# A change to a kernel

A Trainium2 kernel in Tile. Each change is traced through the code before it is run; then its result is given, and at the end why.

## The inputs

From the reference program:

~~~python
D_MODEL = 1024
BATCH = 1
SEQ = 512
DEPTH = 2
N_A = DEPTH // 2
N_B = DEPTH - N_A
MEM_LEN = 256
MEM_HEADS = 4
MEM_HEAD_DIM = D_MODEL // 8
MEM_WIDTH = MEM_HEADS * MEM_HEAD_DIM
CONV_DIM = D_MODEL
CONV_WIDTH = 3
FOX_HEADS = 8
FOX_HEAD_DIM = D_MODEL // FOX_HEADS
FOX_WIDTH = FOX_HEADS * FOX_HEAD_DIM
D_FF = ((8 * D_MODEL // 3 + 255) // 256) * 256
Q_BLOCK = 128
RMS_EPS = 1e-6
NEG_INF = float(np.finfo(np.float32).min)
kernel_name = 'yoco_shortconv_fox_macaron_memory'
_drawn_inputs = setup_inputs
def setup_inputs(seed: int = 0) -> dict:
    key = jax.random.key(seed)
    ks = jax.random.split(key, 20)
    f32 = jnp.float32
    def w(k, shape, fan_in):
        return jax.random.normal(k, shape, f32) * (fan_in ** -0.5)
    def gain(k, shape):
        return 1.0 + 0.02 * jax.random.normal(k, shape, f32)
    a_in_cols = 3 * CONV_DIM + MEM_WIDTH
    b_in_cols = FOX_WIDTH + MEM_WIDTH
    return {
        'x': jax.random.normal(ks[0], (BATCH, SEQ, D_MODEL), f32),
        'mem': jax.random.normal(ks[1], (BATCH, MEM_LEN, D_MODEL), f32),
        'ffn_norm': gain(ks[2], (DEPTH, 2, D_MODEL)),
        'ffn_w_gate_up': w(ks[3], (DEPTH, 2, D_MODEL, 2 * D_FF), D_MODEL),
        'ffn_w_down': w(ks[4], (DEPTH, 2, D_FF, D_MODEL), D_FF),
        'mix_norm': gain(ks[5], (DEPTH, D_MODEL)),
        'mem_norm': gain(ks[6], (D_MODEL,)),
        'mem_w_kv': w(ks[7], (DEPTH, D_MODEL, 2 * MEM_WIDTH), D_MODEL),
        'a_w_in': w(ks[8], (N_A, D_MODEL, a_in_cols), D_MODEL),
        'a_conv_w': w(ks[9], (N_A, CONV_WIDTH, CONV_DIM), CONV_WIDTH),
        'a_w_out': w(ks[10], (N_A, CONV_DIM + MEM_WIDTH, D_MODEL), CONV_DIM + MEM_WIDTH),
        'kv_norm': gain(ks[11], (D_MODEL,)),
        'w_kvf': w(ks[12], (D_MODEL, 2 * FOX_WIDTH + FOX_HEADS), D_MODEL),
        'b_f': jax.random.uniform(ks[13], (FOX_HEADS,), f32, minval=1.0, maxval=6.0),
        'b_w_q': w(ks[14], (N_B, D_MODEL, b_in_cols), D_MODEL),
        'b_w_out': w(ks[15], (N_B, FOX_WIDTH + MEM_WIDTH, D_MODEL), FOX_WIDTH + MEM_WIDTH),
        'final_norm': gain(ks[16], (D_MODEL,)),
    }
def setup_inputs(seed=0):
    import zlib
    import numpy as np
    out = dict(_drawn_inputs(seed))
    spreads = {}
    factors = {'ffn_norm': 3.481, 'mem_norm': 8.0, 'kv_norm': 8.0, 'final_norm': 2.856}
    for name, (base, spread) in spreads.items():
        noise = np.random.default_rng([zlib.crc32(name.encode()), seed]).standard_normal(out[name].shape)
        drawn = base * np.exp(spread * noise) if base else spread * noise
        out[name] = __import__('jax').numpy.asarray(drawn.astype(out[name].dtype))
    for name, factor in factors.items():
        out[name] = (out[name] * factor).astype(out[name].dtype)
    return out
~~~

## The kernel

This version passes the check below. Parts that the changes do not touch are left out, as marked.

~~~python
# ... lines 1 to 4 stand in the diff
from concourse import mybir
from concourse._compat import with_exitstack
F32 = mybir.dt.float32
F32R = mybir.dt.float32r
AF = mybir.ActivationFunctionType
ALU = mybir.AluOpType
AX = mybir.AxisListType
PSUM = bass.MemoryType.PSUM
P = 128
T = 512
D = 1024
KD = D // P
FF = 2816
NF = FF // P
# ... lines 19 to 25 stand in the diff
TB = T // P
EPS = 1e-6
SCALE = P**-0.5
NEG = -(2.0**126)
# ... lines 30 to 40 stand in the diff
            self.units.append(({"ap": ap[:, at : at + w], "step": step}, None))
# ... lines 42 to 52 stand in the diff
        if q is None:
            ap, step = item["ap"], item["step"]
            w = ap.shape[1]
            item["raw"] = self.tile("wr")
            for a in range(0, w, step):
# ... lines 58 to 89 stand in the diff
        item, q = self.units[i]
        self.load_to(i + 1)
# ... lines 92 to 101 stand in the diff
            yield (
                self.nc.scalar.activation(hi[:, c], raw[:, c], AF.Copy),
                self.nc.vector.tensor_tensor(
# ... lines 105 to 110 stand in the diff
        while self.split < min(len(self.units), i + 1 + ahead):
# ... lines 112 to 118 stand in the diff
    nc = tc.nc
    cpool = ctx.enter_context(tc.tile_pool(name="cpool", bufs=1))
    wpool = ctx.enter_context(tc.tile_pool(name="wpool", bufs=2))
    spool = ctx.enter_context(tc.tile_pool(name="spool", bufs=1))
    small = ctx.enter_context(tc.tile_pool(name="small", bufs=4))
    ppool = ctx.enter_context(tc.tile_pool(name="ppool", bufs=1, space=PSUM))
    W = Weights(nc, wpool)
    count = [0]
# ... lines 127 to 133 stand in the diff
        return slot(tag, F32R), slot(tag, F32R)
    def keep(tile_):
        d = tc.dram_tile([P, T], F32, name=name("kept"))
        r = tile_.dtype == F32R
        nc.sync.dma_start(out=d, in_=tile_.bitcast(F32) if r else tile_)
        def back(tag="s"):
            t = slot(tag, tile_.dtype)
# ... lines 141 to 149 stand in the diff
    onesr, idr, maskr = (cpool.tile([P, P], F32R, name=s) for s in ("onesr", "idr", "maskr"))
    selr = cpool.tile([64, NH], F32R, name="selr")
# ... lines 152 to 160 stand in the diff
    def split_scaled(src, g, hi, lo):
        return nc.scalar.activation(hi, src, AF.Copy, scale=g), nc.vector.scalar_tensor_tensor(
            out=lo, in0=src, scalar=g, in1=hi.bitcast(F32), op0=ALU.mult, op1=ALU.subtract
        )
    class Stats:
        def __init__(self, n=T):
            self.n, self.ss, self.row, self.col = n, None, None, None
        def add(self, x, engine=nc.vector):
            sq = slot("t")
            i = nc.scalar.activation(sq, x, AF.Square)
            if self.ss is None:
                self.ss = sq
            else:
                engine.tensor_tensor(out=self.ss, in0=self.ss, in1=sq, op=ALU.add)
            return i
        def step1(self, c=None):
            c = c or slice(0, self.n)
            n = c.stop - c.start
            hi, lo = slot("t", F32R), slot("t", F32R)
            split(self.ss[:, c], hi[:, :n], lo[:, :n])
            tot = bank("aux")
            nc.tensor.matmul(tot[:, :n], onesr, hi[:, :n], start=True, stop=False)
            nc.tensor.matmul(tot[:, :n], onesr, lo[:, :n], start=False, stop=True)
            self.root = slot("t")
            nc.scalar.activation(self.root[:, :n], tot[:, :n], AF.Sqrt, bias=epst, scale=1.0 / D)
            self.row = small.tile([P, T], F32, tag="r", name=name("r"), bufs=2)
            for at in range(0, n, P):
                o = slice(at, at + P)
                nc.vector.reciprocal(self.row[:, o], self.root[:, o])
        def columns(self):
            nb = self.n // P
            ps = bank("aux")
            for b in range(nb):
                c = slice(b * P, (b + 1) * P)
                nc.tensor.transpose(ps[:, c], self.row[:, c], ident)
            self.col = small.tile([P, TB], F32, tag="rc", name=name("rc"))
            nc.scalar.activation(
                self.col[:, :nb], ps[:, : nb * P].rearrange("p (b c) -> p b c", c=P)[:, :, 0], AF.Copy
            )
    class Normed:
        def __init__(self, col):
            self.col, self.hi, self.lo = col, [None] * KD, [None] * KD
        def add(self, k, x):
            self.hi[k], self.lo[k] = parts()
            g = vec[:, self.col + k : self.col + k + 1]
            split_scaled(x, g, self.hi[k], self.lo[k])
    class Quad:
# ... lines 208 to 229 stand in the diff
            split(src, *q)
            self.of[n] = tuple(x[:, :H] for x in q)
            self.of[m] = tuple(x[:, H:] for x in q)
    class Quads:
        def __init__(self, col):
            self.col, self.x, self.quads = col, {}, [None] * KP
        def add(self, k, x):
            g = vec[:, self.col + k : self.col + k + 1]
            self.x[k] = slot("t")
            nc.scalar.activation(self.x[k], x, AF.Copy, scale=g)
            k %= KP
            if k in self.x and k + KP in self.x:
                self.quads[k] = Quad(self.x.pop(k), self.x.pop(k + KP))
# ... lines 243 to 253 stand in the diff
            for p in range(a + 1, b):
                pair(p)
            if i + 1 < len(GROUPS):
                pair(b)
# ... lines 258 to 271 stand in the diff
    plan_ffn(0)
    chunks(A["ain"])
    chunks(A["wout"][0])
    plan_ffn(1)
    plan_ffn(2)
    chunks(A["wqm"])
    chunks(A["wq"][:2])
    chunks(A["wout"][1, :2])
    chunks(A["wq"][2:])
    W.add(A["wf"], (KD * NH,))
    chunks(A["wv"])
    chunks(A["wk"])
    chunks(A["wout"][1, 2:])
    plan_ffn(3, last=True)
    X = [slot() for _ in range(KD)]
    M = [slot() for _ in range(KD // 2)]
    first = W.load()
    nc.sync.dma_start(out=vec, in_=A["vec"])
    for i, t in enumerate(M):
        if i % 2 == 0:
            next(first)
        k = slice(2 * i, 2 * i + 2)
        nc.sync.dma_start(out=t.rearrange("p (a m) -> p a m", m=ML), in_=A["memT"][:, k, :])
    nc.vector.memset(epst, EPS)
    zero = slot(dt=F32R)
    nc.vector.memset(zero.bitcast(F32), 0.0)
    warm = bank()
    for _ in range(10):
        nc.tensor.matmul(warm, zero[:, :P], zero, start=True, stop=True)
    def block(w, i):
        return w[0][:, i * P : (i + 1) * P], w[1][:, i * P : (i + 1) * P]
    def project(nd, n=T, mid=None):
        w = W.next()
        ps = bank()
        for k in range(KD):
            if mid and k == 2:
                mid()
            mm3(ps[:, :n], *block(w, k), nd.hi[k], nd.lo[k], k == 0, k == KD - 1)
        return ps
    def project_tokens(nd, nb, mid={}):
        ps = [bank() for _ in range(nb)]
        for half in range(4):
            if half in mid:
                mid[half]()
            wh, wl = W.next()
            for b in range(nb):
                c = slice(b * P, (b + 1) * P)
                for i in range(2):
# ... lines 320 to 405 stand in the diff
                    q.add(k, new[k])
                nst.add(new[k])
                if last:
                    last.add(k, new[k])
        def down(i):
            a, b = GROUPS[i]
            end = i == len(GROUPS) - 1
            for p in range(a, b):
                if p not in quad:
                    combine(p)
# ... lines 416 to 441 stand in the diff
                nc.vector.scalar_tensor_tensor(
                    out=y[:, c], in0=ps, scalar=0.5, in1=y[:, c], op0=ALU.mult, op1=ALU.add
                )
            last.finish((KP - 1, KD - 1), new, product, add)
        def pairs(p):
            pair(p)
            if not any(p == b for _, b in GROUPS) and p != GROUPS[-1][1] - 1:
                combine(p)
        order_ffn(pairs, down)
        return new, nst, nxt
    class OutProj:
        def __init__(self, x, y, nk, cols=None):
            self.x, self.y, self.nk, self.cols = x, y, nk, cols
            self.st, self.nxt = Stats(), [c() for c in cols or []]
            self.w, self.ps, self.done = {}, {}, [0] * KD
        def run(self, d, upto, ahead=Weights.SPLIT):
            per = KD // self.nk
            if d // per not in self.w:
                self.w[d // per] = W.next(ahead)
            if d not in self.ps:
                self.ps[d] = bank()
            for k in range(self.done[d], upto):
                wh, wl = block(self.w[d // per], d % per * self.nk + k)
                mm3(self.ps[d], wh, wl, *self.y[k], k == 0, k == self.nk - 1)
            self.done[d] = upto
        def finish(self):
            for d in range(KD):
                self.run(d, self.nk)
                k = d if self.nk == MH else BY_PAIRS[d]
                x = self.x[k]
                nc.vector.tensor_tensor(out=x, in0=x, in1=self.ps[d], op=ALU.add)
                if self.cols is not None:
                    for q in self.nxt:
                        q.add(k, x)
                    self.st.add(x)
            return self.st, self.nxt
    def scaled(ps, scalar, r):
        t = slot("t")
        nc.vector.scalar_tensor_tensor(
            out=t, in0=ps, scalar=scalar, in1=r, op0=ALU.mult, op1=ALU.mult
        )
        q = parts()
        split(t, *q)
        return q
    def col4(s):
        return small.tile([P, TB], F32, tag=s, name=name(s), bufs=4)
    def pipeline(n, lead, project_, scores, turn, values, fill):
        fill = list(fill)
        def ahead(i):
            if i < n:
                project_(i)
            elif fill:
# ... lines 494 to 512 left out
    def mem_heads(q, mk, mv, y):
        es, pts = {}, {}
        def scores(h):
            nm, sums, e, pair = col4("nm"), col4("su"), [], None
            for b in range(TB):
# ... lines 518 to 523 left out
                if b % 2:
                    nc.vector.tensor_reduce(
                        out=nm[:, b - 1 : b + 1], in_=ps.rearrange("p (a m) -> p a m", m=ML),
                        axis=AX.X, op=ALU.max, negate=True,
# ... lines 528 to 556 left out
    for k in range(KD):
        if k % 4 == 0:
            in_order(next(w0))
        if k % 2 == 0:
            both = parts()
        c = slice(k % 2 * ML, (k % 2 + 1) * ML)
        mn.hi[k], mn.lo[k] = both[0][:, c], both[1][:, c]
# ... lines 564 to 567 left out
    for _ in range(W.SPLIT):
        for pair in W.begin():
# ... lines 570 to 572 left out
    st, quads = Stats(), Quads(V_FFN)
# ... lines 574 to 584 left out
    for l in range(2):
        wait = []
        for h in range(MH):
            if l == 0 and h == 2:
                mem_stats()
            wait.append((h, project(mn, ML)))
# ... lines 591 to 599 left out
            for i, ps in wait:
                t, both = slot("t"), slot(dt=F32R)
# ... lines 602 to 609 left out
        for b, ps in enumerate(vs):
# ... lines 611 to 616 left out
    X, st, (nd,) = ffn(0, X, quads.quads, st, [lambda: Normed(V_MIX)])
    def queries(q, nd, st):
        wait = []
        def project_(h):
            wait.append((h, project(nd, mid=st.step1 if h == 1 else None)))
            if h:
                for i, ps in wait:
                    q[i] = scaled(ps, SCALE, st.row)
                wait.clear()
# ... lines 626 to 633 left out
        nc.scalar.activation(acc, v, AF.Copy, scale=w[2])
# ... lines 635 to 643 left out
    q, ym, yt, early = {}, {}, [], []
    def conv_early():
        early.append(project(nd))
        if len(early) == 3:
            conv_channels(0, *early)
    pipeline(
        MH, 3, queries(q, nd, st), *mem_heads(q, *mem_back(0), ym), [conv_early] * 4
    )
    for ch in range(1, KD):
        pc = early[3] if ch == 1 else project(nd)
        conv_channels(ch, pc, project(nd), project(nd))
    OutProj(X, ym, MH).finish()
    st, (quads,) = OutProj(X, yt, KD, [lambda: Quads(V_FFN + 8)]).finish()
    X, st2, (quads,) = ffn(1, X, quads.quads, st, [lambda: Quads(V_FFN + 16)])
    X0 = [keep(x) for x in X]
    X, st, (nd,) = ffn(2, X, quads.quads, st2, [lambda: Normed(V_MIX + 8)])
    q, ym, Q, kvn = {}, {}, {}, Normed(V_KV)
    def fox_query():
        Q[len(Q)] = scaled(project(nd), SCALE, st.row)
    pipeline(MH, 3, queries(q, nd, st), *mem_heads(q, *mem_back(1), ym), [fox_query] * 4)
    for k in range(KD):
        kvn.add(k, X0[k]("t"))
    OutProj(X, ym, MH).finish()
    for _ in range(4):
        fox_query()
    st2.columns()
    rkv, rkvc = st2.row, st2.col
    wf = W.next()
    psf = bank("aux")
    for k in range(KD):
        m = slice(k * NH, (k + 1) * NH)
        mm3(psf[:NH, :], wf[0][:, m], wf[1][:, m], kvn.hi[k], kvn.lo[k], k == 0, k == KD - 1)
    z, e, w1, lw, dw, rw = (slot("t")[:NH, :] for _ in range(6))
    nc.vector.tensor_tensor(out=z, in0=psf[:NH, :], in1=rkv[:NH, :], op=ALU.mult)
    nc.vector.tensor_scalar(out=z, in0=z, scalar1=vec[:NH, V_BF : V_BF + 1], scalar2=None, op0=ALU.add)
    nc.vector.scalar_tensor_tensor(out=e, in0=z, scalar=-1.0, in1=z, op0=ALU.mult, op1=ALU.min)
    nc.scalar.activation(e, e, AF.Exp)
    nc.vector.tensor_scalar(out=w1, in0=e, scalar1=1.0, scalar2=None, op0=ALU.add)
    nc.scalar.activation(lw, w1, AF.Ln)
    nc.vector.reciprocal(rw, w1)
    nc.vector.scalar_tensor_tensor(out=dw, in0=w1, scalar=-1.0, in1=e, op0=ALU.add, op1=ALU.subtract)
    nc.vector.tensor_tensor(out=dw, in0=dw, in1=rw, op=ALU.mult)
    nc.vector.tensor_tensor(out=lw, in0=lw, in1=dw, op=ALU.subtract)
    nc.vector.scalar_tensor_tensor(out=z, in0=z, scalar=0.0, in1=lw, op0=ALU.min, op1=ALU.subtract)
    cT, cp = slot("t"), slot(dt=F32R)
    nc.vector.memset(cT[:32, :], 0.0)
    nc.vector.memset(e, 1.0)
    nc.vector.tensor_tensor_scan(out=cT[:NH, :], data0=e, data1=z, initial=0.0, op0=ALU.mult, op1=ALU.add)
    nc.scalar.activation(cp[:32, :], cT[:32, :], AF.Copy)
    nc.vector.tensor_tensor(
        out=cp[32:64, :], in0=cT[:32, :], in1=cp[:32, :].bitcast(F32), op=ALU.subtract
    )
# ... lines 696 to 704 stand in the diff
    for b in range(TB):
        nc.tensor.transpose(
            pq[:, b * NH : (b + 1) * NH], cT[:NH, b * P : (b + 1) * P], ident[:NH, :NH]
        )
    cq = small.tile([P, TB, NH], F32, tag="cq", name="cq", bufs=1)
    nc.scalar.activation(cq.rearrange("p b h -> p (b h)"), pq[:, : TB * NH], AF.Copy)
    nc.scalar.activation(idr, ident, AF.Copy)
    nc.scalar.activation(maskr, cst[:, C_MASK : C_MASK + P], AF.Copy)
    nc.scalar.activation(selr, cst[:64, C_SEL:], AF.Copy)
    project_values(1)
    yt, kk, vv, es, pts = {}, {}, {}, {}, {}
    S_AT = [(1, 0), (2, 0), (1, P), (0, 0)]
    P_AT = [(0, 0), (1, 0), (2, 0), (1, 3 * P)]
    WIDTH = [T, T, 2 * P]
    def keys(h):
        kk[h] = scaled(project(kvn), 1.0, rkv)
    def scores(h):
        pc = bank("aux")
# ... lines 723 to 725 left out
        ck = slot("t")
        nc.scalar.activation(ck, pc, AF.Copy)
        mx, nm, sums = col4("mx"), col4("nm"), col4("su")
        ps, t = [bank() for _ in range(3)], [slot("t") for _ in range(3)]
        es[h] = [None] * TB
        for blocks in ((3,), (0, 2), (1,)):
            at = []
            for b in blocks:
                i, o = S_AT[b]
                n, c = (b + 1) * P, slice(b * P, (b + 1) * P)
                s, es[h][b] = ps[i][:, o : o + n], t[i][:, o : o + n]
                mm3(s, Q[h][0][:, c], Q[h][1][:, c], kk[h][0][:, :n], kk[h][1][:, :n], True, False)
                nc.tensor.matmul(s[:, c], idr, maskr, start=False, stop=True)
                at.append((b, s, n))
            for b, s, n in at:
                nc.vector.tensor_tensor_reduce(
                    out=es[h][b], in0=s, in1=ck[:, :n], scale=1.0, scalar=-3.0e38, op0=ALU.subtract,
                    op1=ALU.max, accum_out=mx[:, b : b + 1],
                )
        nc.vector.tensor_tensor(out=mx, in0=mx, in1=cq[:, :, h], op=ALU.add)
        nc.vector.tensor_tensor(out=nm, in0=cq[:, :, h], in1=mx, op=ALU.subtract)
        for b, o in enumerate(es[h]):
            nc.scalar.activation(o, o, AF.Exp, bias=nm[:, b : b + 1], accum_out=sums[:, b : b + 1])
        normalise(es[h], sums)
    def turn(h):
        vv[h] = parts()
        for b in range(TB):
            c = slice(b * P, (b + 1) * P)
            v = V[h // 4 * TB + b][:, h % 4 * P : (h % 4 + 1) * P]
            nc.scalar.activation(vv[h][0][:, c], v, AF.Copy)
            nc.gpsimd.tensor_tensor(out=vv[h][1][:, c], in0=v, in1=vv[h][0][:, c].bitcast(F32), op=ALU.subtract)
        pt = [bank() for _ in range(3)]
        pts[h] = [parts() for _ in range(3)]
        for i in range(3):
            for b in range(TB):
                if P_AT[b][0] == i:
                    for q in range(b, TB):
                        at = P_AT[b][1] + (q - b) * P
# ... lines 764 to 768 left out
    def values(h):
        ps = bank()
        for b in range(TB):
            i, at = P_AT[b]
# ... lines 773 to 785 left out
    st, (quads,) = op.finish()
    class Last:
# ... lines 788 to 792 left out
        def small(self, s):
            return small.tile([P, 2], F32, tag=s, name=name(s), bufs=2)
        def gain(self, d, y, h):
            n = self.N
            nc.scalar.activation(
                self.xg[h][d // 2][:, d % 2 * n : (d % 2 + 1) * n], y[:, h * n : (h + 1) * n], AF.Copy,
                scale=vec[:, V_FIN + d : V_FIN + d + 1],
            )
        def add(self, d, y):
            for h in range(2):
                self.gain(d, y, h)
        def columns(self, tot, x, at, first=False, last=False):
# ... lines 805 to 809 left out
        def finish(self, ks, x, product, add):
            n = self.N
            cs = [slice(0, n), slice(n, T)]
            tot, sq, diag, row = [None] * 2, [None] * 2, [None] * 2, [None] * 2
# ... lines 814 to 821 left out
            def sums(h):
                for i in range(2):
                    self.columns(tot[h], sq[h], i * n, last=i == 1)
                root, r = self.small("root"), self.small("rinv")
                nc.scalar.activation(root, tot[h][:, :2], AF.Sqrt, bias=epst, scale=1.0 / D)
                nc.vector.reciprocal(r, root)
                diag[h] = slot("t")
                nc.vector.tensor_tensor(
                    out=diag[h][:, :n].rearrange("p (b c) -> p b c", c=P),
                    in0=ident.unsqueeze(1).to_broadcast([P, 2, P]),
                    in1=r.unsqueeze(2).to_broadcast([P, 2, P]),
                    op=ALU.mult,
                )
                for k in ks:
                    self.gain(k, x[k], h)
            def rows(h):
                rb = bank()
                nc.tensor.matmul(rb[:, :n], ones, diag[h][:, :n], start=True, stop=True)
                row[h] = slot("t")
                nc.scalar.activation(row[h][:, :n], rb[:, :n], AF.Copy)
            def results(h, engines):
                for i, engine in enumerate(engines):
                    o = slot("t").rearrange("p (a t) -> p a t", t=n)
                    engine.tensor_tensor(
                        out=o, in0=self.xg[h][i].rearrange("p (a t) -> p a t", t=n),
                        in1=row[h][:, :n].unsqueeze(1).to_broadcast([P, 2, n]), op=ALU.mult,
# ... lines 848 to 850 left out
            for h in range(2):
                for i in range(2):
                    ps = bank()
                    mid = {2: lambda h=h: before(h)} if i == 0 else {}
                    if h == 1 and i == 1:
                        mid = {0: lambda: sums(0)}
                    product(i, ps[:, :n], h, mid)
# ... lines 858 to 860 left out
            sums(1)
            rows(1)
            results(1, [v, v, v, g])
    ffn(3, X, quads.quads, st, [], last=Last())
def laid_out(a):
    f = np.float32
    def tiles(w):
        k, n = w.shape[-2] // P, w.shape[-1] // P
        v = w.reshape(*w.shape[:-2], k, P, n, P)
        return np.moveaxis(v, (-2, -3), (-4, -3))
    def pairs(t, per):
        n = t.shape[0]
        v = t.reshape(n // per, per, *t.shape[1:])
        return np.ascontiguousarray(np.moveaxis(v, 1, 2)).reshape(n // per, P, -1)
    def moving(w):
        n = w.shape[1] // T
        v = w.reshape(2, 4, P, n, T).transpose(3, 0, 2, 1, 4)
        return np.ascontiguousarray(v).reshape(2 * n, P, 4 * T)
    def cols(v):
        return np.asarray(v).reshape(-1, P).T
    g = {}
    g["xT"] = np.ascontiguousarray(a["x"][0].T.reshape(KD, P, T).transpose(1, 0, 2))
    g["memT"] = np.ascontiguousarray(a["mem"][0].T.reshape(KD, P, ML).transpose(1, 0, 2))
    gu = tiles(a["ffn_w_gate_up"].reshape(4, D, 2 * FF))
    gate, up = gu[:, :NF], gu[:, NF:]
# ... lines 886 to 897 stand in the diff
    g["mkv"] = np.stack(
        [np.concatenate([pairs(tiles(mkv[l][:, :T]), 2), moving(mkv[l][:, T:])]) for l in range(2)]
    )
    t = tiles(a["a_w_in"][0])
    order = [24, 25, 26, 27] + [i for c in range(KD) for i in (8 + c, 16 + c, c)]
    g["ain"] = pairs(t[order], 2)
    def outw(w):
        t = tiles(w)
        return np.concatenate([pairs(t[:, :, KD:], 4), pairs(t[BY_PAIRS][:, :, :KD], 2)])
    g["wout"] = np.stack([outw(a["a_w_out"][0]), outw(a["b_w_out"][0])])
    kvf = a["w_kvf"]
    g["wv"] = moving(kvf[:, D : 2 * D])
    g["wf"] = np.ascontiguousarray(kvf[:, 2 * D :].reshape(KD, P, NH).transpose(1, 0, 2)).reshape(P, -1)
    tk, tq = tiles(kvf[:, :D]), tiles(a["b_w_q"][0])
    g["wqm"] = pairs(tq[NH:], 2)
    g["wk"], g["wq"] = pairs(tk, 2), pairs(tq[:NH], 2)
    vec = np.zeros((P, NVEC), f)
    vec[:, V_FFN : V_FFN + 32] = cols(a["ffn_norm"])
# ... lines 916 to 919 left out
    vec[:, V_CONV : V_CONV + 24] = a["a_conv_w"][0].reshape(3, KD, P).transpose(2, 1, 0).reshape(P, 24)
    vec[:NH, V_BF] = a["b_f"]
    g["vec"] = vec
    cst = np.zeros((P, NCONST), f)
    cst[:, C_ID : C_ID + P] = np.eye(P)
    cst[:, C_ONE : C_ONE + P] = 1.0
    cst[:, C_MASK : C_MASK + P] = np.where(np.triu(np.ones((P, P)), 1) > 0, NEG, 0.0)
    cst[np.arange(NH), C_SEL + np.arange(NH)] = 1.0
    cst[32 + np.arange(NH), C_SEL + np.arange(NH)] = 1.0
    g["cst"] = cst
    return g
def kernel(**inputs):
    import concourse.bacc as bacc
    from concourse.bass_utils import run_bass_kernel_spmd
    given = laid_out({k: np.asarray(v) for k, v in inputs.items()})
    nc = bacc.Bacc("TRN2", target_bir_lowering=False, num_devices=1, dynamic_dma_scratch_size=2048)
    arrays, aps = {}, {}
    for k, v in given.items():
        v = np.ascontiguousarray(v)
        arrays[f"in_{k}"] = v
        aps[k] = nc.dram_tensor(
            f"in_{k}", v.shape, mybir.dt.from_np(v.dtype), kind="ExternalInput"
        ).ap()
    out = nc.dram_tensor("out_0", (P, KD, T), F32, kind="ExternalOutput").ap()
# ... lines 944 to 947 left out
    return np.ascontiguousarray(got.transpose(1, 0, 2).reshape(D, T).T)[None]
~~~

## The check

Each version is built for the chip and then run in the instruction-level simulator with its race detector on. The run must end, and the outputs must be finite and agree with the reference within bounds. A version can fail by a data race, a semaphore race, a deadlock, NaN or inf, wrong values, a read of memory that it has not written, or a refusal by the build. The simulator fills memory that was never written with NaN and refuses most reads of bytes that still belong to an earlier tile. Tile gives a tile its slot at its first write; tiles of one tag take their slots in the order in which the code first writes them, while other ready work may be reordered; a deadlock over slots is found when the kernel is built. The race detector takes semaphore waits and drains, with what follows from them, as order. Queue order serves between TensorE's matmuls and transposes, except in the row-tile case below; on another engine it does not order a compute instruction's write after an earlier compute instruction's read, whatever the distance. It also counts as data races, when nothing orders them, two engines on one PSUM bank and 32-partition quadrant, reads included; two matmuls from different row tiles of one tiling mode into one bank and quadrant; and two Pool instructions in which different Q7 cores both read or both write the same 16 partitions, the cores being counted from each operand's start partition. A wait on an engine's compute instruction covers its earlier compute instructions. Most reads of SBUF or PSUM bytes last written under another tensor's name are refused, padding included.

## Change 1, to the kernel above

~~~diff
--- before.py
+++ after.py
@@ -1,4 +1,4 @@
-from contextlib import ExitStack
+from contextlib import ExitStack, nullcontext
 import numpy as np
 import concourse.bass as bass
 import concourse.tile as tile
@@ -19,7 +19,7 @@
 H = T // 2
 KP = KD // 2
 BY_PAIRS = [k for d in range(KP) for k in (d, d + KP)]
-GROUPS = [(0, 3), (3, 6), (6, 9), (9, 11)]
+GROUPS = [(0, 4), (4, 8), (8, 11)]
 ML = 256
 MH = 4
 NH = 8
@@ -30,11 +30,12 @@
 V_FFN, V_MIX, V_MEM, V_KV, V_FIN, V_CONV, V_BF, NVEC = 0, 32, 48, 56, 64, 72, 96, 97
 C_ID, C_ONE, C_MASK, C_SEL, NCONST = 0, 128, 256, 384, 392
 class Weights:
-    LOAD, SUMS, SPLIT = 8, 5, 2
+    LOAD, SPLIT = 8, 2
+    CHAIN = [(0, 0), (1, 1), (3, 0), (2, 2), (2, 0), (3, 2), (1, 0)]
     def __init__(self, nc, pool):
         self.nc, self.pool = nc, pool
         self.units, self.parts = [], {}
-        self.loaded = self.summed = self.split = self.used = 0
+        self.loaded = self.split = self.used = self.count = 0
     def add(self, ap, widths=(1024, 1024), step=1024):
         at = 0
         for w in widths:
@@ -42,11 +43,13 @@
             at += w
         assert at == ap.shape[1]
     def block(self, ap):
-        item = {"ap": ap, "w": ap.shape[1] // 4}
-        return [(item, q) for q in range(4)]
-    def tile(self, tag, dt=F32, bufs=4):
-        n = self.count = getattr(self, "count", 0) + 1
-        return self.pool.tile([P, 1024], dt, tag=tag, name=f"{tag}{n}", bufs=bufs)
+        w = ap.shape[1] // 4
+        item = {"ap": [ap[:, i * w : (i + 1) * w] for i in range(4)], "w": w, "raw": {}}
+        self.units += [(item, q) for q in range(7)]
+    def tile(self, tag, dt=F32):
+        self.count += 1
+        bufs = {"wr": 3, "ws": 2, "wh": 4, "wl": 4}[tag]
+        return self.pool.tile([P, 1024], dt, tag=tag, name=f"{tag}{self.count}", bufs=bufs)
     def load(self):
         item, q = self.units[self.loaded]
         self.loaded += 1
@@ -58,32 +61,14 @@
                 c = slice(a, min(a + step, w))
                 self.nc.sync.dma_start(out=item["raw"][:, c], in_=ap[:, c])
                 yield
-        elif "r" not in item:
-            w = item["w"]
-            item["r"] = [self.tile("wr") for _ in range(2)]
-            for r, a in zip(item["r"], (0, 2 * w)):
-                self.nc.sync.dma_start(out=r[:, : 2 * w], in_=item["ap"][:, a : a + 2 * w])
+        elif self.CHAIN[q][1] not in item["raw"]:
+            a, to = self.CHAIN[q]
+            t = item["raw"][to] = self.tile("wr" if to else "ws")
+            self.nc.sync.dma_start(out=t[:, : item["w"]], in_=item["ap"][a])
     def load_to(self, n):
         while self.loaded < min(len(self.units), n):
             for _ in self.load():
                 pass
-    def sums(self):
-        item, q = self.units[self.summed]
-        self.summed += 1
-        if q is None or "s" in item:
-            return
-        self.load_to(self.summed)
-        w, (r0, r1) = item["w"], item["r"]
-        a11, a12, a22, a21 = r0[:, :w], r0[:, w : 2 * w], r1[:, :w], r1[:, w : 2 * w]
-        item["s"] = sa, sb = [self.tile("ws") for _ in range(2)]
-        tt = self.nc.gpsimd.tensor_tensor
-        tt(out=sa[:, :w], in0=a21, in1=a22, op=ALU.add)
-        tt(out=sa[:, w : 2 * w], in0=sa[:, :w], in1=a11, op=ALU.subtract)
-        tt(out=sb[:, :w], in0=a12, in1=sa[:, w : 2 * w], op=ALU.subtract)
-        tt(out=sb[:, w : 2 * w], in0=a11, in1=a21, op=ALU.subtract)
-    def sums_to(self, n):
-        while self.summed < min(len(self.units), n):
-            self.sums()
     def begin(self):
         i = self.split
         self.split += 1
@@ -92,10 +77,9 @@
         if q is None:
             step, raw, w = item["step"], item["raw"], item["ap"].shape[1]
         else:
-            self.sums_to(i + 1)
-            w = item["w"] * (1 if q == 3 else 2)
-            step, raw = w, (item["r"][0], *item["s"], item["r"][1])[q]
-        hi, lo = self.tile("wh", F32R, 4), self.tile("wl", F32R, 4)
+            step = w = item["w"]
+            raw = item["raw"][self.CHAIN[q][1]]
+        hi, lo = self.tile("wh", F32R), self.tile("wl", F32R)
         self.parts[i] = (hi, lo)
         for a in range(0, w, step):
             c = slice(a, min(a + step, w))
@@ -105,6 +89,11 @@
                     out=lo[:, c], in0=raw[:, c], in1=hi[:, c].bitcast(F32), op=ALU.subtract
                 ),
             )
+        if q is not None:
+            for a, to in self.CHAIN[q + 1 :]:
+                if to == self.CHAIN[q][1]:
+                    self.nc.gpsimd.dma_start(out=raw[:, :w], in_=item["ap"][a], accum_op=ALU.add)
+                    break
     def next(self, ahead=SPLIT):
         i = self.used
         self.used += 1
@@ -112,7 +101,6 @@
             for _ in self.begin():
                 pass
         self.load_to(i + 1 + self.LOAD)
-        self.sums_to(i + 1 + self.SUMS)
         return self.parts.pop(i)
 @with_exitstack
 def model(ctx: ExitStack, tc: tile.TileContext, A, out):
@@ -127,7 +115,7 @@
     def name(s):
         count[0] += 1
         return f"{s}_{count[0]}"
-    SLOTS = {"s": 58, "t": 16}
+    SLOTS = {"s": 65, "t": 14}
     def slot(tag="s", dt=F32):
         return spool.tile([P, T], dt, tag=tag, name=name(tag), bufs=SLOTS[tag])
     def parts(tag="s"):
@@ -141,9 +129,17 @@
             nc.sync.dma_start(out=t.bitcast(F32) if r else t, in_=d)
             return t
         return back
-    def bank(tag="mm", n=T):
-        bufs = {"mm": 7, "aux": 1}[tag]
-        return ppool.tile([P, n], F32, tag=tag, name=name(tag), bufs=bufs)
+    spare = []
+    def banks():
+        return ppool.tile([P, 2 * T], F32, tag="mm", name=name("mm"), bufs=3)
+    def bank(tag="mm"):
+        if tag == "aux":
+            return ppool.tile([P, T], F32, tag="aux", name=name("aux"), bufs=2)
+        if not spare:
+            two = banks()
+            spare.append(two[:, T:])
+            return two[:, :T]
+        return spare.pop()
     cst = cpool.tile([P, NCONST], F32, name="cst")
     vec = cpool.tile([P, NVEC], F32, name="vec")
     epst = cpool.tile([P, 1], F32, name="epst")
@@ -152,9 +148,10 @@
     ident = cst[:, C_ID : C_ID + P]
     ones = cst[:, C_ONE : C_ONE + P]
     def mm3(ps, wh, wl, xh, xl, first, last, more=False):
-        nc.tensor.matmul(ps, wh, xh, start=first, stop=False, skip_group_check=more)
-        nc.tensor.matmul(ps, wh, xl, start=False, stop=False, skip_group_check=more)
-        nc.tensor.matmul(ps, wl, xh, start=False, stop=last, skip_group_check=more)
+        i = nc.tensor.matmul(ps, wh, xh, start=first, stop=more, skip_group_check=more)
+        nc.tensor.matmul(ps, wh, xl, start=False, stop=more, skip_group_check=more)
+        nc.tensor.matmul(ps, wl, xh, start=False, stop=last or more, skip_group_check=more)
+        return i
     def split(src, hi, lo):
         nc.scalar.activation(hi, src, AF.Copy)
         nc.vector.tensor_tensor(out=lo, in0=src, in1=hi.bitcast(F32), op=ALU.subtract)
@@ -208,22 +205,23 @@
         def __init__(self, b1, b2, whole=False):
             ts = slot("t"), slot("t")
             b11, b12, b21, b22 = b1[:, :H], b1[:, H:], b2[:, :H], b2[:, H:]
-            t1, t2, t3, t4 = ts[0][:, :H], ts[0][:, H:], ts[1][:, :H], ts[1][:, H:]
+            t1, t3, t2, t4 = ts[0][:, :H], ts[0][:, H:], ts[1][:, :H], ts[1][:, H:]
             tt = nc.gpsimd.tensor_tensor
-            tt(out=t1, in0=b12, in1=b11, op=ALU.subtract)
-            tt(out=t2, in0=b22, in1=t1, op=ALU.subtract)
-            tt(out=t4, in0=b21, in1=t2, op=ALU.subtract)
             tt(out=t3, in0=b22, in1=b12, op=ALU.subtract)
+            tt(out=t1, in0=b11, in1=b12, op=ALU.subtract)
+            tt(out=t2, in0=t1, in1=b22, op=ALU.add)
+            tt(out=t4, in0=t2, in1=b21, op=ALU.subtract)
             self.of = {}
             self.two(b11, "B11")
             self.four(b2, "B21", "B22")
-            self.four(ts[0], "T1", "T2")
-            self.four(ts[1], "T3", "T4")
+            self.four(ts[0], "T1", "T3")
+            self.two(t2, "T2", True)
+            self.two(t4, "T4")
             if whole:
                 self.two(b12, "B12")
-        def two(self, src, n):
+        def two(self, src, n, turned=False):
             q = slot(dt=F32R)
-            split(src, q[:, :H], q[:, H:])
+            (split_scaled if turned else split)(src, *([-1.0] if turned else []), q[:, :H], q[:, H:])
             self.of[n] = (q[:, :H], q[:, H:])
         def four(self, src, n, m):
             q = parts()
@@ -243,11 +241,6 @@
     def chunks(ap):
         for i in range(ap.shape[0]):
             W.add(ap[i])
-    def by_two(items):
-        for a in range(0, len(items), 2):
-            pair = [W.block(ap) for ap in items[a : a + 2]]
-            for q in range(4):
-                W.units += [u[q] for u in pair]
     def order_ffn(pair, down):
         pair(0)
         for i, (a, b) in enumerate(GROUPS):
@@ -258,14 +251,13 @@
             down(i)
     def plan_ffn(n, last=False):
         def down(i):
-            items = [A[f"dn{i}"][n, d] for d in range(KP)]
+            W.block(A[f"dn{i}"][n, 0])
             if last and i == len(GROUPS) - 1:
-                by_two(items[:2])
-                W.units += W.block(items[2])
-                W.add(A["dnl"], (1024,))
+                W.block(A["dns"])
+                W.add(A["dnl"], (A["dnl"].shape[1] // 2,) * 2)
             else:
-                by_two(items)
-        order_ffn(lambda p: by_two([A["gu"][n, 2 * p], A["gu"][n, 2 * p + 1]]), down)
+                W.block(A[f"dn{i}"][n, 1])
+        order_ffn(lambda p: W.block(A["gu"][n, p]), down)
     W.add(A["mkv"][0, 0], step=512)
     chunks(A["mkv"][0, 1:])
     chunks(A["mkv"][1])
@@ -320,86 +312,118 @@
                     k, m = 2 * half + i, slice(i * T, (i + 1) * T)
                     mm3(ps[b], nd.hi[k][:, c], nd.lo[k][:, c], wh[:, m], wl[:, m], k == 0, k == KD - 1)
         return ps
-    UNITS = [("B11", "B21"), ("T1", "T2"), ("B22", "T3"), ("T4",)]
+    UNITS = ["B11", "B21", "T3", "T4", "T2", "T1", "B22"]
+    primed = []
     def products(items, quads, early=()):
         nk = len(quads)
-        banks = [{} for _ in items]
         late = [k for k in range(nk) if k not in early]
-        held = []
-        def product(b, ps, w, half, n, ks):
+        qs = []
+        for it in items:
+            q = banks()
+            new = len(primed) < 3
+            if new:
+                primed.append(q)
+            qs.append((q, not new))
+            it.seeded = not new
+        begun, held = {}, []
+        def product(i, u, n, w, ks):
+            q, seeded = qs[i]
+            at = {"B21": 0, "T3": T + H, "T4": T + H}.get(n, T)
+            ps = q[:, at : at + H]
             for k in ks:
-                c = slice((half * nk + k) * P, (half * nk + k + 1) * P)
-                begins = n in ("B11", "B21", "T1")
-                first = begins and k == (early or late)[0]
-                mm3(ps[:, :H], w[0][:, c], w[1][:, c], *quads[k].of[n], first, k == late[-1], not begins)
-        at = {"B11": ("x", "x1"), "B21": ("y", "y"), "T1": ("z", "z1"), "T2": ("x", "x2"),
-              "B22": ("z", "z2"), "T3": ("x", "x3"), "T4": ("x", "x4")}
-        for u, names in enumerate(UNITS):
-            for it, b in zip(items, banks):
-                w = W.next()
-                for half, n in enumerate(names):
-                    bank_, said = at[n]
-                    if n in ("B11", "B21", "T1"):
-                        b[bank_] = bank()
-                    if u == 0 and early:
-                        product(b, b[bank_], w, half, n, early)
-                        held.append((it, b, b[bank_], w, half, n, said))
-                    else:
-                        product(b, b[bank_], w, half, n, range(nk))
-                        it(said, b[bank_][:, :H])
-            if u == 0 and early:
-                for it, b, ps, w, half, n, said in held:
-                    product(b, ps, w, half, n, late)
-                    it(said, ps[:, :H])
+                c = slice((i * nk + k) * P, (i * nk + k + 1) * P)
+                first = k == (early or late)[0] and (n == "B11" or n == "B21" and not seeded)
+                with tc.issue_after(begun[i]) if n == "T3" and k == 0 else nullcontext():
+                    m = mm3(ps, w[0][:, c], w[1][:, c], *quads[k].of[n], first, True, True)
+                if n == "B11" and first:
+                    begun[i] = m.ins
+            return ps
+        for u, n in enumerate(UNITS):
+            w = W.next()
+            for i, it in enumerate(items):
+                if u < 2 and early:
+                    ps = product(i, u, n, w, early)
+                    held.append((i, it, u, n, w))
+                else:
+                    ps = product(i, u, n, w, range(nk))
+                    it(n, ps, qs[i][0])
+            if u == 1:
+                for i, it, u_, n_, w_ in held:
+                    it(n_, product(i, u_, n_, w_, late), qs[i][0])
     def ffn(n, x, quads, st, cols, last=None):
         nst, nxt = Stats(), [c() for c in cols]
         new = list(x)
         hidden, quad = {}, {}
-        def gated(j):
-            g, h = slot("t"), slot("t")
-            def read(said, ps):
-                if said in ("x1", "x2"):
-                    nc.scalar.activation(g[:, :H] if said == "x1" else g[:, H:], ps, AF.Copy)
-                elif said in ("y", "z2"):
-                    o = g[:, :H] if said == "y" else g[:, H:]
-                    nc.vector.tensor_tensor(out=o, in0=ps, in1=o, op=ALU.add)
-                    if said == "z2":
-                        nc.vector.tensor_tensor(out=g, in0=g, in1=st.row, op=ALU.mult)
-                        nc.scalar.activation(g, g, AF.Silu)
-                        nc.gpsimd.tensor_tensor(out=g, in0=g, in1=st.row, op=ALU.mult)
-                elif said == "z1":
-                    nc.scalar.activation(h[:, H:], ps, AF.Copy)
-                elif said == "x3":
-                    nc.vector.tensor_tensor(out=h[:, H:], in0=ps, in1=h[:, H:], op=ALU.add)
-                    nc.vector.tensor_tensor(out=h[:, H:], in0=h[:, H:], in1=g[:, H:], op=ALU.mult)
-                else:
-                    nc.vector.tensor_tensor(out=h[:, :H], in0=ps, in1=g[:, :H], op=ALU.mult)
-                    hidden[j] = h
-            return read
+        primed.clear()
+        spare.clear()
+        class Gated:
+            def __init__(self, j):
+                self.j, self.a, self.b = j, slot("t"), slot("t")
+            def __call__(self, n, ps, q):
+                both = q.rearrange("p (a t) -> p a t", t=T)
+                y, c, z = q[:, :H], q[:, H:T], q[:, T + H :]
+                a, b = self.a, self.b
+                if n == "B11":
+                    if p_first(self.j):
+                        st.step1()
+                        turned()
+                    to = y if self.seeded else b[:, :H]
+                    nc.scalar.activation(to, ps, AF.Copy)
+                elif n == "B21" and not self.seeded:
+                    nc.vector.tensor_tensor(out=y, in0=y, in1=b[:, :H], op=ALU.add)
+                elif n == "T3":
+                    nc.scalar.activation(a[:, :H], ps, AF.Copy)
+                elif n == "T2":
+                    nc.scalar.activation(a[:, H:], ps, AF.Copy)
+                    nc.vector.tensor_tensor(out=z, in0=z, in1=a[:, H:], op=ALU.add)
+                elif n == "T1":
+                    nc.vector.tensor_tensor(out=c, in0=ps, in1=a[:, :H], op=ALU.add)
+                    nc.vector.tensor_tensor(
+                        out=b.rearrange("p (a t) -> p a t", t=H), in0=both[:, :, H:],
+                        in1=less[0].rearrange("p (a t) -> p a t", t=H), op=ALU.mult,
+                    )
+                elif n == "B22":
+                    g = slot("t")
+                    nc.vector.tensor_tensor(
+                        out=g.rearrange("p (a t) -> p a t", t=H), in0=both[:, :, :H],
+                        in1=st.row.rearrange("p (a t) -> p a t", t=H), op=ALU.mult,
+                    )
+                    nc.scalar.activation(g, g, AF.Silu)
+                    for o, i in ((slice(0, H), slice(H, T)), (slice(H, T), slice(0, H))):
+                        nc.gpsimd.tensor_tensor(out=g[:, o], in0=g[:, o], in1=b[:, i], op=ALU.mult)
+                    hidden[self.j] = g
+        less = []
+        def p_first(j):
+            return j == 0
+        def turned():
+            r = small.tile([P, T], F32, tag="nr", name=name("nr"), bufs=1)
+            for o, i in ((slice(0, H), slice(H, T)), (slice(H, T), slice(0, H))):
+                nc.scalar.activation(r[:, o], st.row[:, i], AF.Copy, scale=-1.0)
+            less.append(r)
         def pair(p):
-            its = [gated(2 * p), gated(2 * p + 1)]
-            if p == 0:
-                first = its[0]
-                def its0(said, ps):
-                    if said == "x1":
-                        st.step1()
-                    first(said, ps)
-                its[0] = its0
-            products(its, quads, (0, 1) if p == 0 else ())
+            products([Gated(2 * p), Gated(2 * p + 1)], quads, (0, 1) if p == 0 else ())
         def combine(p):
             whole = last and p >= GROUPS[-1][0]
             quad[p] = Quad(hidden.pop(2 * p), hidden.pop(2 * p + 1), whole)
-        def added(d):
-            where = {"x1": (d, 0), "y": (d, 0), "z1": (d + KP, 1), "x2": (d, 1), "z2": (d, 1),
-                     "x3": (d + KP, 1), "x4": (d + KP, 0)}
-            def read(said, ps):
-                k, h = where[said]
-                c = slice(h * H, (h + 1) * H)
-                x = new[k][:, c]
-                nc.vector.scalar_tensor_tensor(
-                    out=x, in0=ps, scalar=0.5, in1=x, op0=ALU.mult, op1=ALU.add
-                )
-            return read
+        class Added:
+            def __init__(self, d):
+                self.d = d
+                self.sb = None
+            def __call__(self, n, ps, q):
+                y = q[:, :H]
+                if n == "B11":
+                    nc.scalar.activation(y, ps, AF.Copy)
+                elif n in ("T3", "T4", "T2", "T1"):
+                    o = new[self.d + KP][:, H:] if n in ("T3", "T1") else new[self.d + KP][:, :H]
+                    nc.vector.scalar_tensor_tensor(
+                        out=o, in0=ps, scalar=-0.5, in1=o, op0=ALU.mult, op1=ALU.add
+                    )
+                elif n == "B22":
+                    o = new[self.d].rearrange("p (a t) -> p a t", t=H)
+                    nc.vector.scalar_tensor_tensor(
+                        out=o, in0=q.rearrange("p (a t) -> p a t", t=T)[:, :, :H], scalar=0.5, in1=o,
+                        op0=ALU.mult, op1=ALU.add,
+                    )
         def out(d):
             for k in (d, d + KP):
                 for q in nxt:
@@ -416,26 +440,28 @@
             qs = [quad.pop(p) for p in range(a, b)]
             if end and last:
                 last.begin(nst)
-            early = range(len(qs) - 1) if end else ()
             for d in (0, 2):
                 if end and last and d == 2:
-                    products([added(2)], qs)
+                    products([Added(2)], qs)
                     out(2)
                     last_tiles(qs)
                     return
-                products([added(d), added(d + 1)], qs, early if d == 0 else ())
+                products([Added(d), Added(d + 1)], qs)
                 if end:
                     out(d)
                     out(d + 1)
             if not end:
                 combine(b)
         def last_tiles(qs):
-            w, n = W.next(), 2 * len(qs)
+            n, ws = 2 * len(qs), []
             def product(i, ps, h, mid={}):
+                if len(ws) == i:
+                    ws.append(W.next())
+                w = ws[i]
                 for f in range(n):
                     if f in mid:
                         mid[f]()
-                    o = (i * n + f) * P
+                    o = f * P
                     x = qs[f // 2].of[("B11", "B12", "B21", "B22")[f % 2 * 2 + h]]
                     mm3(ps, w[0][:, o : o + P], w[1][:, o : o + P], *x, f == 0, f == n - 1)
             def add(y, ps, c):
@@ -696,9 +722,7 @@
     V = []
     def project_values(n):
         for b, ps in enumerate(project_tokens(kvn, TB)):
-            if b % 2 == 0:
-                v = W.tile("ws")
-            V.append(v[:, b % 2 * T : (b % 2 + 1) * T])
+            V.append(slot())
             nc.scalar.activation(V[-1], ps, AF.Copy, scale=rkvc[:, b : b + 1])
     project_values(0)
     pq = bank("aux")
@@ -886,12 +910,20 @@
     def blocks(a11, a12, a22, a21):
         v = np.concatenate([a11, a12, a22, a21], axis=-2)
         return np.ascontiguousarray(v).reshape(*v.shape[:-2], -1)
-    g["gu"] = blocks(gate[..., :KP, :], gate[..., KP:, :], up[..., KP:, :], up[..., :KP, :])
+    def two(v, axis):
+        v = v.reshape(*v.shape[:axis], v.shape[axis] // 2, 2, *v.shape[axis + 1 :])
+        v = np.moveaxis(v, axis + 1, axis + 2)
+        return v.reshape(*v.shape[: axis + 2], -1, P)
+    g["gu"] = blocks(
+        *(two(v, 1) for v in (gate[..., :KP, :], gate[..., KP:, :], up[..., KP:, :], up[..., :KP, :]))
+    )
     dn = tiles(a["ffn_w_down"].reshape(4, FF, D))
     for i, (p, q) in enumerate(GROUPS):
         f1, f2 = slice(2 * p, 2 * q, 2), slice(2 * p + 1, 2 * q, 2)
         m1, m2 = dn[:, :KP], dn[:, KP:]
-        g[f"dn{i}"] = blocks(m1[..., f1, :], m1[..., f2, :], m2[..., f2, :], m2[..., f1, :])
+        four = m1[..., f1, :], m1[..., f2, :], m2[..., f2, :], m2[..., f1, :]
+        g[f"dn{i}"] = blocks(*(two(v, 1) for v in four))
+    g["dns"] = blocks(*(v[3, 2] for v in four))
     rest = slice(2 * GROUPS[-1][0], NF)
     g["dnl"] = np.concatenate([dn[3, k][:, rest].reshape(P, -1) for k in (KP - 1, KD - 1)], axis=1)
     mkv = a["mem_w_kv"]
~~~

### Trace

1. Hunks in order.
   - Import of `nullcontext`; `GROUPS` goes from four groups to (0,4), (4,8), (8,11).
   - `Weights`: `sums` is gone. `CHAIN` gives seven units per block; tags are "wr" 3, "ws" 2, "wh" 4, "wl" 4. Loads are per quarter block; `begin` adds further quarters by `gpsimd.dma_start(..., accum_op=ALU.add)`.
   - `SLOTS` s 58→65, t 16→14. PSUM "mm" becomes 3 tiles of two banks, "aux" 2.
   - `mm3` returns its first matmul and changes `stop`.
   - `Quad` has new signs and groupings.
   - `plan_ffn`, `products`, `Gated`, `Added`, `last_tiles` are rewritten.
   - `V` moves from "ws" tiles to `slot()`. `laid_out` repacks `gu` and `dn`, and adds `dns`.

2. Space. PSUM: 3 × 2 + 2 = 8 banks, exactly the eight that exist. SBUF per partition: "s"+"t" goes 74→79 tiles of 2048 B, +10240. Weight tiles go 16→13 of 4096 B, −12288. The new "nr" [P,512] is +2048. The net is 0 bytes, so the passing total stands.

3. Layout against indices. `gate[..., :KP, :]` is (4,22,P,4,P); `two(v, 1)` gives (4,11,P,8,P); four concatenated and flattened give 4096 columns, so `w` = 1024. `(i * nk + k) * P` with nk = 4 reaches 8 blocks of 128, which agrees. `dn0` gives (4,2,P,8,P), index 0 or 1 for d pairs (0,1) and (2,3). `dn2` has nk = 3 and w = 768. `dns` takes `v[3, 2]`, (P,3,P) each, w = 384, for the single `Added(2)`. `dnl` is 2 × 6 × 128 = 1536, added as 768 + 768; `o = f * P` with f to 5 fits. Unit counts in `plan_ffn` match seven `W.next()` per `products` and two in `last_tiles`.

4. Chain contents. Quarters are a11, a12, a22, a21. Buffer 0 holds a11 (q0), a11+a21 (q2), +a22 (q4), +a12 (q6). Buffer 1 holds a12 (q1). Buffer 2 holds a22 (q3), then a22+a21 (q5). The `CHAIN[q + 1 :]` search with `break` adds exactly the next one. Could an accumulate overtake the split that still reads `raw`, or the load? Both splits precede it in code and touch the same tile, so Tile records the write-after-read, and the next split waits on the DMA. Only one accumulate per buffer is in flight, because a split stands between each two; this meets the Trainium skill's warning in "DMA: Bandwidth & Descriptors" about accumulates beside other accesses. Accumulation is on GpSimd, the only legal issuer there, fp32 to fp32.

5. Does the algebra close? Write A21 = −a21 and A22 = −a22. The usual seven-product scheme has P1 = a11·B11, P2 = a12·B21, P7 = (a11+a21)(B22−B12), P4 = −a22·T4, P5 = (a22+a21)(B11−B12), P6 = (a11+a21+a22)(−T2), P3 = (all four)·B22. `t1` is b11−b12, `t2 = t1 + b22` is T2, `t4 = t2 − b21`, and `two(t2, "T2", True)` negates T2. All match. C21 and C22 therefore come out negated. `Added` uses `scalar=-0.5` for them and `Gated` multiplies by `less`, which is −row with halves swapped.

6. `Gated` halves. x is bank 1 low, z bank 1 high, y bank 0 low, c bank 0 high. T3: a low = P7. T4 accumulates, z = P7−P4. T2: x = P1+P6, z gains it, giving C21. T1: c = x + P7 = C22. `both[:, :, H:]` is (c, z) times `less` = (−row high, −row low), so b = (up high, up low). B22: (y, x) = (C11, C12) times row; the crossed product `g[:, o] * b[:, i]` puts low with low. Right. In `Added`, T3 and T1 go to the H: half, T4 and T2 to :H, summing P7 + (P1+P6+P5) and (P7−P4) + (P1+P6). Right. Each VectorE instruction has one PSUM input and fp32 output.

7. Written bits in bank 1. T3 begins at T+H with `first` False. Will it overwrite? B11's first matmul has start and lies in the same 2 KiB bank, so per the Trainium skill's "PSUM — Partial Sum Buffer" it clears the whole bank's bits but sets only its own 256 columns. T3 then finds clear bits and overwrites. Could the scheduler put T3 first, having no overlapping columns? Tile keeps same-bank accesses within the tile in order, and `tc.issue_after(begun[i])` on k == 0 adds an edge too; later k of T3 write the same region after it. No other start touches bank 1 of that tile. T2, T1 and B22 accumulate on set bits.

8. Written bits in bank 0. For a seeded item ScalarE writes P1 into y and B21 has no start. The page says an engine write leaves the bits alone, so they must already be set. The first three tiles of each `ffn` give B21 a start, which sets them. Suspicion: slots come from a free pool, so could the fourth tile land on an unprimed slot? Tiles 1 and 2 are live together, but tile 3 could reuse one of theirs. The last visible users before `ffn` are projections or OutProj writing from column 0 over at least 256 columns, or an earlier `ffn`, so the bits over :H are set in that case too. Nothing in `products` starts in bank 0 apart from the primed B21. The suspicion closes.

9. `early` in pair 0. B11 and B21 run k = 0,1, then are held; both items are tiles 1 and 2, unseeded, so B21 before the B11 read is harmless. `begun` is set only on the starting call. `st.step1()` and `turned()` come at item 0's B11, before T1 reads `less[0]`. Two weights are held plus two split ahead: four "wh", four slots. Unit 4's split waits for unit 0, whose late matmuls are already written.

10. "s" slots. A `Quad` takes 1+2+2+1+1 = 7. Four input quads 28, four hidden quads 28, X 8: 64 of 65. `combine(4)` comes after `down(0)`, and the next group repeats 64. In `ffn(3)` the whole quads take 8, with 28+8+16 before the end. Around `kvn`: X 8, nd 16, Q 8, ym 8, kvn 16 = 56. In the fox heads X 8, kvn 16, V 8, cp 1 and Q plus yt about 16 leave 16 for kk, vv, pts. The pipeline's lead is left out, so that margin cannot be summed. The old 58 without V compares with 57 beside V.

11. "t" slots: a pair needs 4 for a,b, 2 for g, up to 2 waiting hidden and 2 for a `Quad`, plus statistics; 14 suffices there.

12. PSUM pairing. A two-bank tile is freed only when both halves are done. Does `spare` pin tiles into a cycle? `bank()` hands out the second half before opening a new tile, and `spare.clear()` separates it from `products`. `project_tokens` with four banks and a leftover half spans three tiles, which fits. `early` conv banks can pin two tiles, while the third cycles as its copies need no later bank. The fox OutProj's held banks are in left-out lines.

13. Same-bank accesses, such as ScalarE reading x while TensorE writes z, are ordered by Tile within the tile. Pool adds keep partitions 0–127 on both sides, so cores do not cross.

14. Weighing. No printed line gives a wrong value or an unordered access. The riskiest access is T3's startless write, closed by B11's start, which Tile's same-bank order keeps ahead of it. Remaining risk is slot or bank pressure in unprinted stages and the small `dynamic_dma_scratch_size=2048` now that Pool issues DMAs. A pass is the forecast.

Verdict before the run: it passes the check (chance of passing: 71 in 100).

### Result

The version passed the check. It also gave the right result on a Trainium2 chip.

## Why change 1 passed

A near version deadlocked:

~~~text
DeadlockException: Deadlock detected!
Tile s_206_1851 (needed by I-1852, InstActivation from kernel.py::156) is waiting for a slot of tag 's' of pool 'spool' (bufs=63); all of that tag's slots are held by s_104_686, s_105_689, s_106_690, s_107_693, s_108_694, s_109_697, s_110_700, s_117_752, s_118_755, s_119_756, s_120_759, s_121_760, s_122_763, s_123_766, s_149_1065, s_150_1068, s_151_1069, s_152_1072, s_153_1073, s_154_1076, s_155_1079, s_166_1323, s_167_1326, s_168_1327, s_169_1330, s_170_1331, s_171_1334, s_172_1337, s_183_1580, s_184_1583, s_185_1584, s_186_1587, s_187_1588, s_188_1591, s_189_1594, s_1_77, s_200_1837, s_201_1 [cut]
[cut]
~~~

From that version to this one:

~~~diff
--- before.py
+++ after.py
@@ -116,5 +116,5 @@
         count[0] += 1
         return f"{s}_{count[0]}"
-    SLOTS = {"s": 63, "t": 16}
+    SLOTS = {"s": 65, "t": 14}
     def slot(tag="s", dt=F32):
         return spool.tile([P, T], dt, tag=tag, name=name(tag), bufs=SLOTS[tag])
@@ -149,7 +149,7 @@
     ones = cst[:, C_ONE : C_ONE + P]
     def mm3(ps, wh, wl, xh, xl, first, last, more=False):
-        i = nc.tensor.matmul(ps, wh, xh, start=first, stop=False, skip_group_check=more)
-        nc.tensor.matmul(ps, wh, xl, start=False, stop=False, skip_group_check=more)
-        nc.tensor.matmul(ps, wl, xh, start=False, stop=last, skip_group_check=more)
+        i = nc.tensor.matmul(ps, wh, xh, start=first, stop=more, skip_group_check=more)
+        nc.tensor.matmul(ps, wh, xl, start=False, stop=more, skip_group_check=more)
+        nc.tensor.matmul(ps, wl, xh, start=False, stop=last or more, skip_group_check=more)
         return i
     def split(src, hi, lo):
@@ -335,5 +335,5 @@
                 first = k == (early or late)[0] and (n == "B11" or n == "B21" and not seeded)
                 with tc.issue_after(begun[i]) if n == "T3" and k == 0 else nullcontext():
-                    m = mm3(ps, w[0][:, c], w[1][:, c], *quads[k].of[n], first, k == late[-1], not first)
+                    m = mm3(ps, w[0][:, c], w[1][:, c], *quads[k].of[n], first, True, True)
                 if n == "B11" and first:
                     begun[i] = m.ins
~~~

The tightest place is the "s" count at the first down projection. `GROUPS` now begins (0, 4), so four hidden quads are built before `down(0)` can free any. Each `Quad` takes seven slots (`two`, `four`, `four`, `two`, `two`: 1+2+2+1+1).

The four input quads stay live until the last pair (28), the hidden quads take 28 and `X` takes 8: 64. `SLOTS = {"s": 65, "t": 14}` covers that with one spare. The old first group (0, 3) needed 28+21+8 = 57 of 58.

The near version had 63. Its message says `s_206_1851` waits for tag 's', needed by an InstActivation. The names s_149 to s_155, s_166 to s_172, s_183 to s_189 and then s_200 on fit four hidden quads of seven, so s_206 is likely the seventh tile of the fourth, the 64th live one. The holder list is cut, but 8+28+27 = 63 fits. A slot is freed only when its readers have run, and `down(0)` needs that last tile first.

The differing `stop` flags and the `more` argument are not named by the message; that 64 slots would do is not run.

The values rest among other things on T3's startless write coming behind B11's start; `tc.issue_after(begun[i])` asks for that order as well as Tile's same-bank order, and the near version has that line too.

The trace in hindsight. Step 10 decided the matter: "64 of 65" recounts as 28+28+8, and the near version's 63 falls one short. Step 14 ranked T3's startless write as riskiest instead, which the near run does not test. The result settles the open doubts: the fox-stage slot margin of step 10 and the held banks of step 12, both resting on left-out lines; step 11's sum for "t", asserted without the statistics; step 8's reliance on which PSUM slot a tile receives; and the 2048 scratch size with Pool-issued DMAs.

To carry over. When a change enlarges the groups that are built before their consumer runs, add up every live tile of the tag at the moment just before that consumer, and compare the total with `bufs`.
